# A change to a kernel

A Trainium2 kernel in raw Bass for eight cores. Each change is traced through the code before it is run; then its result is given, and at the end why.

## The reference

~~~python
import jax, jax.numpy as jnp
from jax import lax
import numpy as np
D_MODEL = 1024
BATCH = 4
SEQ = 8192
DEPTH = 1
DEC_BATCH = 16
DEC_SEQ = 64
PAST_LEN = 1024
CHUNK = 64
POOL_WINDOWS = (2, 4, 8, 16)
N_POOL_GROUPS = len(POOL_WINDOWS)
POOL_WIDTH = D_MODEL // 2
POOL_GROUP_DIM = POOL_WIDTH // N_POOL_GROUPS
POOL_HIST = max(POOL_WINDOWS) - 1
GMLP_CHUNK = 128
N_GMLP_HEADS = 4
GMLP_WIDTH = D_MODEL - POOL_WIDTH
GMLP_HEAD_DIM = GMLP_WIDTH // N_GMLP_HEADS
MIX_WIDTH = POOL_WIDTH + GMLP_WIDTH
IN_WIDTH = POOL_WIDTH + 2 * GMLP_WIDTH
D_FF = 4 * D_MODEL
EPS = 1e-6
kernel_name = "hymba_pool_gmlp_stream_step"
def _rmsnorm(x, g):
    xf = x.astype(jnp.float32)
    y = xf * lax.rsqrt(jnp.mean(xf * xf, axis=-1, keepdims=True) + EPS)
    return (y * g.astype(jnp.float32)).astype(x.dtype)
def _pool_mixer(a, hist, pos0, pool_w, pool_scale):
    B, T, _ = a.shape
    xc = jnp.concatenate([hist.astype(a.dtype), a], axis=1)
    cs = jnp.cumsum(xc.astype(jnp.float32), axis=1)
    cs0 = jnp.concatenate([jnp.zeros((B, 1, POOL_WIDTH), jnp.float32), cs], axis=1)
    pos = pos0 + jnp.arange(T)
    means = []
    for g, w in enumerate(POOL_WINDOWS):
        sl = slice(g * POOL_GROUP_DIM, (g + 1) * POOL_GROUP_DIM)
        s = cs0[:, POOL_HIST + 1:, sl] - cs0[:, POOL_HIST + 1 - w:POOL_HIST + 1 - w + T, sl]
        cnt = jnp.minimum(pos + 1, w).astype(jnp.float32)
        means.append(s / cnt[None, :, None])
    m = jnp.concatenate(means, axis=-1)
    d = (m - a.astype(jnp.float32)).astype(a.dtype)
    d = d.reshape(B, T, N_POOL_GROUPS, POOL_GROUP_DIM)
    out = jnp.einsum('btgc,gce->btge', d, pool_w).reshape(B, T, POOL_WIDTH) * pool_scale
    new_hist = xc[:, -POOL_HIST:]
    return out, new_hist
def _gmlp_gate(u, v, gmlp_ws, gmlp_b):
    B, T, _ = v.shape
    L = min(T, GMLP_CHUNK)
    idx = jnp.arange(L)
    mask = (idx[None, :] // CHUNK) <= (idx[:, None] // CHUNK)
    wsm = jnp.where(mask[None], gmlp_ws[:, :L, :L], jnp.zeros((), gmlp_ws.dtype))
    vr = v.reshape(B, T // L, L, N_GMLP_HEADS, GMLP_HEAD_DIM)
    mixed = jnp.einsum('gij,bnjgd->bnigd', wsm, vr)
    mixed = mixed + gmlp_b[:, :L].T[None, None, :, :, None]
    return u * mixed.reshape(B, T, GMLP_WIDTH)
def _layer(x, pool_hist, pos0, norm1_g, w_in, pool_w, pool_scale, gmlp_ws, gmlp_b,
           w_out, norm2_g, w_up, w_down):
    h = _rmsnorm(x, norm1_g)
    z = h @ w_in
    a = z[..., :POOL_WIDTH]
    u = jax.nn.gelu(z[..., POOL_WIDTH:POOL_WIDTH + GMLP_WIDTH])
    v = jax.nn.gelu(z[..., POOL_WIDTH + GMLP_WIDTH:])
    pool_out, new_hist = _pool_mixer(a, pool_hist, pos0, pool_w, pool_scale)
    gmlp_out = _gmlp_gate(u, v, gmlp_ws, gmlp_b)
    x = x + jnp.concatenate([pool_out, gmlp_out], axis=-1) @ w_out
    f = _rmsnorm(x, norm2_g) @ w_up
    x = x + jnp.square(jax.nn.relu(f)) @ w_down
    return x, new_hist, v
def setup_inputs(seed: int = 0) -> dict:
    key = jax.random.key(seed)
    ks = jax.random.split(key, 16)
    f32 = jnp.float32
    nrm = lambda k, s, sc: jax.random.normal(k, s, f32) * sc
    return {
        "x_prompt": nrm(ks[0], (BATCH, SEQ, D_MODEL), 1.0),
        "x_sample": nrm(ks[1], (DEC_BATCH, DEC_SEQ, D_MODEL), 1.0),
        "state_pool": nrm(ks[2], (DEPTH, DEC_BATCH, POOL_HIST, POOL_WIDTH), 1.0),
        "norm1_g": 1.0 + nrm(ks[3], (DEPTH, D_MODEL), 0.02),
        "w_in": nrm(ks[4], (DEPTH, D_MODEL, IN_WIDTH), D_MODEL ** -0.5),
        "pool_w": nrm(ks[5], (DEPTH, N_POOL_GROUPS, POOL_GROUP_DIM, POOL_GROUP_DIM), POOL_GROUP_DIM ** -0.5),
        "pool_scale": 1.0 + nrm(ks[6], (DEPTH, POOL_WIDTH), 0.1),
        "gmlp_ws": nrm(ks[7], (DEPTH, N_GMLP_HEADS, GMLP_CHUNK, GMLP_CHUNK), GMLP_CHUNK ** -0.5),
        "gmlp_b": 1.0 + nrm(ks[8], (DEPTH, N_GMLP_HEADS, GMLP_CHUNK), 0.1),
        "w_out": nrm(ks[9], (DEPTH, MIX_WIDTH, D_MODEL), MIX_WIDTH ** -0.5),
        "norm2_g": 1.0 + nrm(ks[10], (DEPTH, D_MODEL), 0.02),
        "w_up": nrm(ks[11], (DEPTH, D_MODEL, D_FF), D_MODEL ** -0.5),
        "w_down": nrm(ks[12], (DEPTH, D_FF, D_MODEL), D_FF ** -0.5),
        "normf_g": 1.0 + nrm(ks[13], (D_MODEL,), 0.02),
    }
def reference(x_prompt, x_sample, state_pool, norm1_g, w_in, pool_w, pool_scale, gmlp_ws,
              gmlp_b, w_out, norm2_g, w_up, w_down, normf_g):
    hp = x_prompt
    hs = x_sample
    pool_p, pool_s, v_s = [], [], []
    for l in range(DEPTH):
        zero_hist = jnp.zeros((hp.shape[0], POOL_HIST, POOL_WIDTH), hp.dtype)
        hp, nhp, _ = _layer(hp, zero_hist, 0, norm1_g[l], w_in[l], pool_w[l], pool_scale[l],
                            gmlp_ws[l], gmlp_b[l], w_out[l], norm2_g[l], w_up[l], w_down[l])
        hs, nhs, vs = _layer(hs, state_pool[l], PAST_LEN, norm1_g[l], w_in[l], pool_w[l],
                             pool_scale[l], gmlp_ws[l], gmlp_b[l], w_out[l], norm2_g[l],
                             w_up[l], w_down[l])
        pool_p.append(nhp)
        pool_s.append(nhs)
        v_s.append(vs)
    y_prompt = _rmsnorm(hp, normf_g)
    y_sample = _rmsnorm(hs, normf_g)
    state_pool_prompt = jnp.stack(pool_p, axis=0)
    state_pool_sample = jnp.stack(pool_s, axis=0)
    state_gmlp_v_sample = jnp.stack(v_s, axis=0)
    return (y_prompt, y_sample, state_pool_prompt, state_pool_sample, state_gmlp_v_sample)
~~~

## The kernel

This version passes the check below. Parts that the changes do not touch are left out, as marked.

~~~python
import contextlib
import numpy as np
import concourse.bass as bass
import concourse.mybir as mybir
from concourse.bass_utils import run_bass_kernel_spmd
F32 = mybir.dt.float32
BF16 = mybir.dt.bfloat16
AF = mybir.ActivationFunctionType
ALU = mybir.AluOpType
NCORES = 8
D = 1024
NTILES = 33
GROUPS = [(0, 3), (3, 2)] + [(5 + 4 * s, 4) for s in range(7)]
NG = len(GROUPS)
LAST = NG - 1
NXS = 9
AW = 560
NRING = 5
# ... lines 19 to 28 left out
class Prog:
# ... lines 30 to 39 left out
    def add(self, eng, fn, reads=(), writes=(), dma=None):
        waits = []
        for r in reads:
            w = self.lastw.get(r)
            if w is not None:
                waits.append(w)
        for wr in writes:
            w = self.lastw.get(wr)
            if w is not None:
                waits.append(w)
            waits.extend(self.readers.get(wr, ()))
        ch = self.engchan[eng] if dma is None else self.chan(dma, 16)
        ch.count += ch.inc
        ev = Ev(ch, ch.count)
        for r in reads:
            self.readers.setdefault(r, []).append(ev)
        for wr in writes:
            self.lastw[wr] = ev
            self.readers[wr] = []
        self.ops[eng].append((fn, waits, ch))
        return ev
    def emit(self, nc, es, final_waits=()):
        for ch in self.chans.values():
            ch.sem = es.enter_context(nc.semaphore(ch.name))
        block = es.enter_context(nc.Block())
        prog = self
        def run(engname, e, final=False):
            waited = {}
            pe_ch = prog.engchan["pe"]
            for fn, waits, chn in prog.ops[engname]:
# ... lines 70 to 75 left out
                for ch, v in need.items():
                    if waited.get(ch, 0) >= v:
                        continue
                    e.wait_ge(ch.sem, v)
                    waited[ch] = v
# ... lines 81 to 86 left out
        def _(e):
            run("pe", e)
        @block.scalar
        def _(e):
            run("act", e)
        @block.vector
        def _(e):
            run("dve", e)
        @block.gpsimd
        def _(e):
            run("pool", e)
        @block.sync
        def _(e):
            run("sp", e, final=True)
def build_nc():
    nc = bass.Bass("TRN2", target_bir_lowering=False)
    def din(name, shape, dt=F32):
# ... lines 104 to 111 stand in the diff
    w_au = din("w_au", [128, 8, 8, 128])
    w_v = din("w_v", [128, 8, 512])
    w_out = din("w_out", [2, 128, 8, 512])
    w_mlp = din("w_mlp", [16, 128, 8, 512])
    pool_wt = din("pool_wt", [128, 4, 128])
    pool_scale = din("pool_scale", [128, 4])
    gmlp_ws = din("gmlp_ws", [128, 4, 128])
    gmlp_b = din("gmlp_b", [4, 128])
    g1 = din("norm1_g", [D])
    g2 = din("norm2_g", [D])
    gf = din("normf_g", [D])
    ident = din("ident", [128, 128])
    invc = din("invc", [128, 64])
    yall = dout("yall", [NTILES * 128, D])
    spp = dout("spp", [128, 4, 15])
    sps = dout("sps", [128, 2, 4, 15])
# ... lines 128 to 133 stand in the diff
            return es.enter_context(nc.sbuf_tensor(name, list(shape), dt))
        XS = sb("XS", [128, NXS, D], F32)
        ST = sb("ST", [128, 32, 512], BF16)
        SB = sb("SB", [128, 16, 256], BF16)
        RING = [sb(f"RING{s}", [128, 8, 512], BF16) for s in range(NRING)]
        WAU = sb("WAU", [128, 8, 8, 128], BF16)
        WV = sb("WV", [128, 8, 512], BF16)
        H2T = sb("H2T", [128, 8, 512], BF16)
        HT = sb("HT", [128, 8, 528], BF16)
        A = sb("A", [128, 4, AW], F32)
        PQ = [sb(f"PQ{j}", [128, AW], F32) for j in range(2)]
        UT = sb("UT", [128, 4, 512], BF16)
        V = sb("V", [128, 4, 512], BF16)
# ... lines 147 to 154 left out
        WSMTS = sb("WSMTS", [128, 4, 128], BF16)
# ... lines 156 to 165 left out
        T0 = SB[:].rearrange("p k t -> p (k t)").rearrange("p (k t) -> p k t", t=512)
# ... lines 167 to 171 left out
        def bank(i):
            return ps[:, i, :]
        def bankbf(i):
            return ps[:, i, :].bitcast(BF16)
        def st_res(lo, hi):
            return [("ST", u) for u in range(lo // 128, (hi + 127) // 128)]
        T0R = [("SB", j) for j in range(8)]
# ... lines 179 to 183 left out
        def xap(i, n, c0=0, c1=D):
# ... lines 185 to 193 left out
        def ht_res(i, n):
            if i == 1:
                return [r for k in range(8) for r in st_res(6144 + k * 256 + n * 128, 6144 + k * 256 + (n + 1) * 128)]
# ... lines 197 to 200 left out
            return MIXP[:, k, t0:t1] if k < 4 else HT[:, k, 16 + t0:16 + t1]
        def mix_res(i, k):
            if i == 0:
                return st_res(k * 384, (k + 1) * 384)
            if i == 1:
                return st_res(8192 + k * 256, 8192 + (k + 1) * 256)
            return [("MIXP", k)] if k < 4 else [("HM", k, n) for n in range(4)]
        def h2t(i):
            return H2T1 if i == 1 else H2T
# ... lines 210 to 216 stand in the diff
            return [(16, 0, ntok(i))]
        def schedule(P, order, record):
            add = P.add
            st = {"wide": True, "front": 0, "up": 0, "hb": 0}
            fin = []
            hbs = {}
            ring_at = {k: n for n, k in enumerate(order)}
            loaded = set()
            def next_front():
                b = st["front"] % 8 if st["wide"] else 5 + st["front"] % 3
                st["front"] += 1
                return b
            def next_up():
                b = st["up"] % 5
                st["up"] += 1
                return b
            def next_hb():
# ... lines 234 to 259 stand in the diff
                if record:
# ... lines 261 to 272 stand in the diff
                                                  accum_out=SS[kind][0:np_, j:j + 1]),
                    reads=res, writes=[("SS", kind, j), "JUNK"])
            def rs(kind, j0, j1, np_=128):
                wr = lambda nm: [(nm, kind, j) for j in range(j0, j1)]
                S, R = SS[kind][0:np_, j0:j1], RS[kind][0:np_, j0:j1]
                add("pool", lambda e: e.tensor_scalar(out=S, in0=S, scalar1=EPS, scalar2=None, op0=ALU.add), writes=wr("SS"))
                add("pool", lambda e: e.tensor_tensor(out=R, in0=S, in1=MHALF[0:np_, 0:j1 - j0], op=ALU.pow),
                    reads=wr("SS") + ["MHALF"], writes=wr("RS"))
            def apply(kind, i, n, gb, gbres):
                hb = next_hb()
                hbs[(kind, i, n)] = hb
                add("dve", lambda e: e.scalar_tensor_tensor(out=HB[hb][:], in0=xap(i, n), scalar=RS[kind][:, n:n + 1], in1=gb[:],
                                                            op0=ALU.mult, op1=ALU.mult),
                    reads=[xres(i, n), ("RS", kind, n), gbres], writes=[("HB", hb)])
            def norm_T(src, res, dst, dst_res, np_=128):
                fb = next_front()
                def tr(e):
                    for k in range(8):
                        i_ = e.transpose(out=bankbf(fb)[:, k * 128:k * 128 + np_], in_=src[0:np_, k * 128:(k + 1) * 128],
# ... lines 292 to 298 left out
            def N1_sq(i, n):
                sq("1", n, xap(i, n), [xres(i, n)])
            def N1_apply(i, n):
                apply("1", i, n, G1B, "G1B")
            def N1_T(i, n):
                hb = hbs[("1", i, n)]
                norm_T(HB[hb], [("HB", hb)], ht(i)[:, :, n * 128:(n + 1) * 128], ht_res(i, n))
            def N2_sq(i, n):
                sq("2", n, xap(i, n), [xres(i, n)])
            def N2_apply(i, n):
                apply("2", i, n, G2B, "G2B")
            def N2_T(i, n):
                hb = hbs[("2", i, n)]
                norm_T(HB[hb], [("HB", hb)], h2t(i)[:, :, n * 128:(n + 1) * 128], h2_res(i, n))
            def load_x(i, n, eng="pool"):
# ... lines 314 to 316 left out
            def WI_au(i, m):
                fb = next_front()
                h0 = 16 if (i == 0 and m < 4) else 0
                T = ntok(i)
                H = ht(i)
                rd = [r for n in range(GROUPS[i][1]) for r in ht_res(i, n)]
                if h0:
                    rd = rd + ["HMh"]
                def mm(e):
                    for k in range(8):
                        rhs = HT[:, k, 0:16 + T] if h0 else H[:, k, 0:T]
                        i_ = e.matmul(bank(fb)[:, 0:h0 + T], lhsT=WAU[:, m, k, :], rhs=rhs, start=(k == 0), stop=(k == 7))
                    return i_
# ... lines 330 to 341 left out
            def WI_v(i, n):
                fb = next_front()
                H = ht(i)
                def mm(e):
                    for k in range(8):
                        i_ = e.matmul(bank(fb)[:, :], lhsT=H[:, k, n * 128:(n + 1) * 128], rhs=WV[:, k, :],
                                      start=(k == 0), stop=(k == 7))
                    return i_
# ... lines 350 to 358 left out
            def PL_pre(i):
                if i != LAST:
                    return
                for s in range(2):
                    c0 = 400 + 80 * s
# ... lines 364 to 367 left out
                for s in range(2):
                    c0 = 465 + 80 * s
                    fin.append(add("sp", lambda e, s=s, c0=c0: e.dma_start(out=sps[:, s], in_=A[:, :, c0:c0 + 15]),
                                   reads=Aall, dma=f"o_sps{s}"))
            def PL(i, g):
                W = AW if i == LAST else 16 + ntok(i)
                src = A[:, g, :]
                cur, curj = None, None
                sh = 1
                for lvl in range(g + 1):
                    dstj = lvl % 2
                    dst = PQ[dstj]
                    lo = 2 * sh - 1
                    base = src if lvl == 0 else cur
                    rd = [("A", g), ("Ah", g)] if lvl == 0 else [("PQ", 1 - dstj)]
# ... lines 383 to 398 left out
            def PL_post(i):
                if i < LAST:
                    T = ntok(i)
                    add("dve", lambda e: e.tensor_copy(out=A[:, :, 0:16], in_=A[:, :, T:T + 16]),
                        reads=[("A", g) for g in range(4)], writes=[("Ah", g) for g in range(4)])
            def gate(i, g):
                fb = next_front()
                nt = GROUPS[i][1]
                T = ntok(i)
                def mm(e):
                    for n in range(nt):
                        wm = WSMTS if (i == LAST and n == 3) else WSMT
                        i_ = e.matmul(bank(fb)[:, n * 128:(n + 1) * 128], lhsT=V[:, n, g * 128:(g + 1) * 128], rhs=wm[:, g, :],
                                      start=True, stop=True)
                    return i_
                add("pe", mm, reads=[("V", n) for n in range(nt)] + ["WSMTa", "WSMTb", "WSMTz"] +
                    (["WSMTS", ("WSMTSd", 0), ("WSMTSd", 1)] if i == LAST else []), writes=[("BANK", fb)])
                npr = nt - 1 if i == LAST else nt
                v3 = lambda a, b, c: bank(fb)[:, a:b].rearrange("p (n c) -> p n c", c=c)
                add("dve", lambda e: e.tensor_tensor(
                    out=v3(0, npr * 128, 128), in0=v3(0, npr * 128, 128),
                    in1=BB[:, g, :].unsqueeze(1).to_broadcast([128, npr, 128]), op=ALU.add),
                    reads=["BB"], writes=[("BANK", fb)])
                if npr < nt:
                    add("dve", lambda e: e.tensor_tensor(
                        out=v3(npr * 128, T, 64), in0=v3(npr * 128, T, 64),
                        in1=BB[:, g, 0:64].unsqueeze(1).to_broadcast([128, 2, 64]), op=ALU.add),
                        reads=["BB"], writes=[("BANK", fb)])
                add("dve", lambda e: e.tensor_tensor(out=mix(i, 4 + g, 0, T), in0=bank(fb)[:, 0:T], in1=UT[:, g, 0:T], op=ALU.mult),
                    reads=[("UT", g)], writes=[("BANK", fb)] + mix_res(i, 4 + g))
            def WO(i, n, hh):
                fb = next_front()
                if i < 2:
# ... lines 432 to 438 stand in the diff
                                      start=(k == 0), stop=(k == 7))
                    return i_
                add("pe", mm, reads=[r for k in range(8) for r in mix_res(i, k)] + wr, writes=[("BANK", fb)])
                x = xap(i, n, hh * 512, (hh + 1) * 512)
                add("dve", lambda e: e.tensor_tensor(out=x, in0=bank(fb)[:, :], in1=x, op=ALU.add),
                    writes=[("BANK", fb), xres(i, n)])
                if i >= 2 and n == GROUPS[i][1] - 1:
                    ring_done(("wo", hh, i))
            def fold(hh, g):
                W = T0 if hh == 0 else T1
                wr = T0R[g:g + 1] if hh == 0 else st_res(12288 + g * 512, 12288 + (g + 1) * 512)
                fb = next_front()
                add("pe", lambda e: e.matmul(bank(fb)[:, :], lhsT=PWT[:, g, :], rhs=W[:, g, :], start=True, stop=True),
                    reads=[("PWT", g)] + wr, writes=[("BANK", fb)])
                add("act", lambda e: e.activation(out=W[:, g, :], in_=bank(fb)[:, :], func=AF.Copy),
                    writes=[("BANK", fb)] + wr)
            def spare(n):
                fb = next_front()
                def mm(e):
                    for k in range(n):
                        i_ = e.matmul(bank(fb)[:, :], lhsT=WSMTS[:, 0, :], rhs=WSMTS[:].rearrange("p g c -> p (g c)"), start=True, stop=True)
                    return i_
                add("pe", mm, reads=["WSMTS"], writes=[("BANK", fb)])
            HID = (lambda j, t0, t1: STF[:, j * 384 + t0:j * 384 + t1], lambda j, t0, t1: STF[:, 6144 + j * 256 + t0:6144 + j * 256 + t1])
            def hid_res(h, j):
                return st_res(j * 384, (j + 1) * 384) if h == 0 else st_res(6144 + j * 256, 6144 + (j + 1) * 256)
            def pair_UP(q, mm_, j, h):
                s = ring_use(("raw", q))
                ub = next_up()
                T = ntok(h)
                HX = h2t(h)
                o = HID[h](j, 0, T)
                def mm(e):
                    for k in range(8):
# ... lines 473 to 479 stand in the diff
            def pair_DN(q, hh, j0, h, n):
                s = ring_use(("raw", q))
                ub = next_up()
                def mm(e):
                    for kk in range(8):
# ... lines 485 to 502 stand in the diff
                s = ring_use(("up", q, i))
                ub = next_up()
                def mm(e):
                    for k in range(8):
# ... lines 507 to 519 stand in the diff
                    [r for k in range(k0, k0 + 4) for r in st_res(k * 512 + rb * 256, k * 512 + (rb + 1) * 256)]
            def ssum(a, b, op, dst, j):
                (aa, ar), (ba, br) = qblk(*a, j), qblk(*b, j)
                oa, orr = (SB[:, j * 4:j * 4 + 4, :], [("SB", 2 * j), ("SB", 2 * j + 1)]) if dst == "SB" else (aa, ar)
                add("dve", lambda e: e.tensor_tensor(out=oa, in0=aa, in1=ba, op=op), reads=ar + br, writes=orr)
            OPER = {1: (0, 0), 2: "SB", 3: (0, 0), 4: (1, 1), 5: "SB", 6: (1, 0), 7: (0, 1)}
            POST = {3: [(0, 1, ALU.add), (1, 1, ALU.add)], 4: [(1, 0, ALU.add)], 5: [(0, 0, ALU.subtract), (0, 1, ALU.add)],
                    7: [(0, 0, ALU.add)], 2: [(1, 0, ALU.add), (1, 1, ALU.subtract)], 1: [(0, 0, ALU.add)],
                    6: [(1, 1, ALU.add)]}
            CONT = {7: 4, 6: 1}
            dnbank = {}
            def DN(i, M, c, n):
                key = ("dn", M, c, i)
                s = ring_use(key)
                if c == 0:
                    dnbank[(M, n)] = dnbank[(CONT[M], n)] if M in CONT else next_up()
                ub = dnbank[(M, n)]
                op = OPER[M]
                k0 = c * 8
                if op == "SB":
                    lh = lambda kk: SB[:, k0 + kk, n * 128:(n + 1) * 128]
                    rd = [("SB", j) for j in range(c * 4, c * 4 + 4)]
                else:
                    rb, kb = op
                    t0 = rb * 256 + n * 128
                    lh = lambda kk: ST[:, kb * 16 + k0 + kk, t0:t0 + 128]
                    rd = [r for kk in range(8) for r in st_res((kb * 16 + k0 + kk) * 512 + t0, (kb * 16 + k0 + kk) * 512 + t0 + 128)]
                def mm(e):
                    for kk in range(8):
                        i_ = e.matmul(bank(ub)[:, :], lhsT=lh(kk), rhs=RING[s][:, kk, :],
# ... lines 550 to 556 stand in the diff
                    for (rb, hh, op_) in POST[M]:
                        x = xap(i, rb * 2 + n, hh * 512, (hh + 1) * 512)
                        add("dve", lambda e, x=x, op_=op_: e.tensor_tensor(out=x, in0=x, in1=bank(ub)[:, :], op=op_),
                            writes=[("BANK", ub), xres(i, rb * 2 + n)])
            def final_sq(i, n):
                sq("f", n, xap(i, n), [xres(i, n)])
            def final_rs(n0, n1):
                rs("f", n0, n1)
            def final_out(i, n, eng="pool", parts=1):
                t = GROUPS[i][0] + n
                w = D // parts
                out = [("XO", slot_x(i, n), p_) for p_ in range(parts)] if parts > 1 else [xres(i, n)]
                for p_ in range(parts):
                    c0, c1 = p_ * w, (p_ + 1) * w
                    x = xap(i, n, c0, c1)
                    add("dve", lambda e, x=x, c0=c0, c1=c1: e.scalar_tensor_tensor(
# ... lines 573 to 607 left out
            rs("1", 0, 1)
            N1_apply(0, 0)
            norm_T(HB[hb_h], [("HB", hb_h)], HT[:, :, 0:16], ["HMh"], 16)
            for n in range(1, 3):
                N1_sq(0, n)
                rs("1", n, n + 1)
                N1_apply(0, n)
                N1_T(0, n - 1)
            N1_T(0, 2)
            for j in range(2):
                add("pool", lambda e, j=j: e.dma_start(out=WV[:, 4 * j:4 * j + 4], in_=w_v[:, 4 * j:4 * j + 4]),
                    writes=[("WV", j)], dma=f"wv{j}")
            add("pool", lambda e: e.dma_start(out=WSMT[0:64], in_=gmlp_ws[0:64]), writes=["WSMTa"], dma="su8")
            add("pool", lambda e: e.dma_start(out=WSMT[64:128, :, 64:128], in_=gmlp_ws[64:128, :, 64:128]),
                writes=["WSMTb"], dma="su9")
# ... lines 623 to 630 stand in the diff
                    N1_sq(1, m - 4)
                    rs("1", m - 4, m - 3)
            PL(0, 0)
            PL(0, 1)
            for n in range(2):
                N1_apply(1, n)
                N1_T(1, n)
            for g in range(2, 4):
                PL(0, g)
            PL_post(0)
            for m in range(4):
                WI_au(1, m)
            for n in range(3):
                WI_v(0, n)
# ... lines 645 to 698 left out
            for c in range(2):
                uq = [2 * c, 2 * c + 1, 2 * c + 4, 2 * c + 5]
                main, sides = [], {}
# ... lines 702 to 742 left out
                else:
# ... lines 744 to 749 left out
                    for hh in range(2):
                        for n in range(4):
                            side(15 + hh * 4 + n, L(WO, 2, n, hh))
                    for n in range(4):
                        side(21 + n, L(N2_sq, 2, n))
                    side(23, L(rs, "2", 0, 2))
                    side(25, L(rs, "2", 2, 4))
                    for n in range(4):
                        side(nup + 2 + n, L(N2_apply, 2, n))
                        side(nup + 4 + n, L(N2_T, 2, n))
                    for n in range(3):
                        side(nup + 16 + n, L(final_sq, 0, n))
                    side(nup + 18, L(final_rs, 0, 3))
                    for n in range(3):
                        side(nup + 19, L(final_out, 0, n))
                run(main, sides)
# ... lines 766 to 834 stand in the diff
        schedule(Prog(), order, True)
        P = Prog()
        fin = schedule(P, order, False)
        P.emit(nc, es, final_waits=fin)
    return nc
_NC_CACHE = {}
def kernel(x_prompt, x_sample, state_pool, norm1_g, w_in, pool_w, pool_scale, gmlp_ws, gmlp_b,
           w_out, norm2_g, w_up, w_down, normf_g):
    f32 = np.float32
# ... lines 844 to 846 left out
    B, S, _ = x_prompt.shape
# ... lines 848 to 888 left out
    res = run_bass_kernel_spmd(nc, in_maps, core_ids=list(range(NCORES)))
    rs = res.results
# ... lines 891 to 905 left out
~~~

## The check

Each version is built for the chip and then run in the instruction-level simulator with its race detector on. The run must end, and the outputs must be finite and agree with the reference within bounds. A version can fail by a data race, a semaphore race, a deadlock, NaN or inf, wrong values, a read of memory that it has not written, or a refusal by the build. The simulator fills memory that was never written with NaN and refuses most reads of bytes that still belong to an earlier tile.

## Change 1, to the kernel above

~~~diff
--- before.py
+++ after.py
@@ -104,8 +104,8 @@
         return nc.dram_tensor(name, list(shape), dt, kind="ExternalInput").ap()
     def dout(name, shape, dt=F32):
         return nc.dram_tensor(name, list(shape), dt, kind="ExternalOutput").ap()
-    def scratch(name):
-        return nc.dram_tensor(name, [128, 8, 512], BF16, kind="Internal").ap()
+    def scratch(name, k=8):
+        return nc.dram_tensor(name, [128, k, 512], BF16, kind="Internal").ap()
     xall = din("xall", [NTILES * 128, D])
     xh = din("xh", [16, D])
     hist = din("hist", [128, 4, 2, 15])
@@ -128,6 +128,7 @@
     vs = dout("vs", [128, 512])
     SCR = {("up", q): scratch(f"scr_up{q}") for q in range(8)}
     SCR.update({("dn", M, c): scratch(f"scr_dn{M}_{c}") for M in range(1, 8) for c in range(2)})
+    SCR.update({("um", M, q): scratch(f"scr_um{M}_{q}", 4) for M in range(1, 8) for q in range(4)})
     SCR.update({("wo", hh): scratch(f"scr_wo{hh}") for hh in range(2)})
     with contextlib.ExitStack() as es:
         def sb(name, shape, dt):
@@ -210,7 +211,8 @@
         def h2_res(i, n):
             if i == 1:
                 return [r for k in range(8) for r in st_res(10240 + k * 256 + n * 128, 10240 + k * 256 + (n + 1) * 128)]
-            return [("H2T", n)]
+            return [("H2T", n, kh) for kh in range(2)]
+        EX = [SB[:].rearrange("p k t -> p (k t)")[:, v * 1024:(v + 1) * 1024].rearrange("p (k t) -> p k t", t=256) for v in range(3)]
         def segs(i):
             if i == LAST:
                 return [(16, 0, 384), (416, 384, 64), (496, 448, 64)]
@@ -234,26 +236,39 @@
                 j = st["hb"] % 3
                 st["hb"] += 1
                 return j
-            def ring_load(at):
-                if at >= len(order):
+            def rgr(s):
+                return [("RING", s, 0), ("RING", s, 1)]
+            def halves(key):
+                return 1 if key[0] == "um" else 2
+            pos, owner = {}, {}
+            for key in order:
+                p_ = len(owner)
+                pos[key] = p_
+                for x in range(halves(key)):
+                    owner[p_ + x] = key
+            freed = set(range(-2 * NRING, 0))
+            def ring_load(key):
+                if key in loaded or any(pos[key] + x - 2 * NRING not in freed for x in range(halves(key))):
                     return
-                key = order[at]
-                s = at % NRING
+                s, h = pos[key] // 2 % NRING, pos[key] % 2
                 loaded.add(key)
+                src = key[:-1]
                 if key[0] == "raw":
                     q = key[1]
-                    add("pool", lambda e: e.dma_start(out=RING[s][:], in_=w_mlp[q]), writes=[("RING", s)], dma=f"ringc{s}")
+                    add("pool", lambda e: e.dma_start(out=RING[s][:], in_=w_mlp[q]), writes=rgr(s), dma=f"ringc{s}")
+                elif key[0] == "um":
+                    add("sp", lambda e: e.dma_start(out=RING[s][:, 4 * h:4 * h + 4], in_=SCR[src]),
+                        reads=[("SCR", src)], writes=[("RING", s, h)], dma=f"ringh{s}_{h}")
                 else:
-                    src = key[:-1]
                     add("sp", lambda e: e.dma_start(out=RING[s][:], in_=SCR[src]),
-                        reads=[("SCR", src)], writes=[("RING", s)], dma=f"ring{s}")
+                        reads=[("SCR", src)], writes=rgr(s), dma=f"ring{s}")
             def raw_store(at):
                 if at < 0 or at >= len(order) or order[at][0] != "raw":
                     return
-                q, s = order[at][1], at % NRING
+                q, s = order[at][1], pos[order[at]] // 2 % NRING
                 dst = ("up", q) if q < 8 else ("dn", 2, q - 8) if q in (8, 9) else ("dn", 5, q - 14) if q in (14, 15) else None
                 if dst is not None:
-                    scr_store(dst, RING[s][:], [("RING", s)], f"scrstc{s}", "pool")
+                    scr_store(dst, RING[s][:], rgr(s), f"scrstc{s}", "pool")
             def scr_store(key, ap, res, dma, eng="sp"):
                 add(eng, lambda e: e.dma_start(out=SCR[key], in_=ap), reads=res, writes=[("SCR", key)], dma=dma)
             def ring_use(key):
@@ -261,12 +276,17 @@
                     if key not in ring_at:
                         ring_at[key] = len(order)
                         order.append(key)
-                    return 0
+                    return 0 if halves(key) == 2 else (0, 0)
                 assert key in loaded, key
-                return ring_at[key] % NRING
+                s = pos[key] // 2 % NRING
+                return s if halves(key) == 2 else (s, pos[key] % 2)
             def ring_done(key):
                 if not record:
-                    ring_load(ring_at[key] + NRING)
+                    for x in range(halves(key)):
+                        freed.add(pos[key] + x)
+                    for x in range(halves(key)):
+                        if pos[key] + x + 2 * NRING in owner:
+                            ring_load(owner[pos[key] + x + 2 * NRING])
                     raw_store(ring_at[key] + 1)
             def sq(kind, j, ap, res, np_=128):
                 add("act", lambda e: e.activation(out=JUNK[0:np_], in_=ap, func=AF.Square, scale=1.0 / 32,
@@ -432,7 +452,7 @@
                     W, wr = (T0, T0R) if hh == 0 else (T1, T1R)
                 else:
                     s = ring_use(("wo", hh, i))
-                    W, wr = RING[s], [("RING", s)]
+                    W, wr = RING[s], rgr(s)
                 def mm(e):
                     for k in range(8):
                         i_ = e.matmul(bank(fb)[:, :], lhsT=mix(i, k, n * 128, (n + 1) * 128), rhs=W[:, k, :],
@@ -473,7 +493,7 @@
                         i_ = e.matmul(bank(ub)[:, 0:T], lhsT=RING[s][:, k, mm_ * 128:(mm_ + 1) * 128], rhs=HX[:, k, 0:T],
                                       start=(k == 0), stop=(k == 7))
                     return i_
-                add("pe", mm, reads=[r for n in range(GROUPS[h][1]) for r in h2_res(h, n)] + [("RING", s)], writes=[("BANK", ub)])
+                add("pe", mm, reads=[r for n in range(GROUPS[h][1]) for r in h2_res(h, n)] + rgr(s), writes=[("BANK", ub)])
                 add("act", lambda e: e.activation(out=o, in_=bank(ub)[:, 0:T], func=AF.Relu),
                     writes=[("BANK", ub)] + hid_res(h, j))
                 add("dve", lambda e: e.tensor_tensor(out=o, in0=o, in1=o, op=ALU.mult), writes=hid_res(h, j))
@@ -485,18 +505,18 @@
                         i_ = e.matmul(bank(ub)[:, :], lhsT=HID[h](j0 + kk, n * 128, (n + 1) * 128), rhs=RING[s][:, kk, :],
                                       start=(kk == 0), stop=(kk == 7))
                     return i_
-                add("pe", mm, reads=[r for kk in range(8) for r in hid_res(h, j0 + kk)] + [("RING", s)], writes=[("BANK", ub)])
+                add("pe", mm, reads=[r for kk in range(8) for r in hid_res(h, j0 + kk)] + rgr(s), writes=[("BANK", ub)])
                 x = xap(h, n, hh * 512, (hh + 1) * 512)
                 add("dve", lambda e: e.tensor_tensor(out=x, in0=bank(ub)[:, :], in1=x, op=ALU.add),
                     writes=[("BANK", ub), xres(h, n)])
             def wsum(M, c, qa, qb, op, dst):
                 sa, sb_ = ring_use(("raw", qa)), ring_use(("raw", qb))
                 if dst is None:
-                    o, wr, ch = RING[sa], [("RING", sa)], f"scrst{sa}"
+                    o, wr, ch = RING[sa], rgr(sa), f"scrst{sa}"
                 else:
                     o, wr, ch = (T0, T0R, "scrstw0") if dst == 0 else (T1, T1R, "scrstw1")
                 add("dve", lambda e: e.tensor_tensor(out=o[:], in0=RING[sa][:], in1=RING[sb_][:], op=op),
-                    reads=[("RING", sa), ("RING", sb_)], writes=wr)
+                    reads=rgr(sa) + rgr(sb_), writes=wr)
                 scr_store(("dn", M, c), o[:], wr, ch)
             def UP(i, m):
                 q = m // 4
@@ -507,13 +527,100 @@
                         i_ = e.matmul(bank(ub)[:, :], lhsT=RING[s][:, k, (m % 4) * 128:(m % 4 + 1) * 128], rhs=H2T[:, k, :],
                                       start=(k == 0), stop=(k == 7))
                     return i_
-                add("pe", mm, reads=[("H2T", n) for n in range(4)] + [("RING", s)], writes=[("BANK", ub)])
+                add("pe", mm, reads=[r for n in range(4) for r in h2_res(i, n)] + rgr(s), writes=[("BANK", ub)])
                 rr = st_res(m * 512, (m + 1) * 512)
                 add("act", lambda e: e.activation(out=ST[:, m, :], in_=bank(ub)[:, :], func=AF.Relu),
                     writes=[("BANK", ub)] + rr)
                 add("dve", lambda e: e.tensor_tensor(out=ST[:, m, :], in0=ST[:, m, :], in1=ST[:, m, :], op=ALU.mult), writes=rr)
-                if m % 4 == 3:
-                    ring_done(("up", q, i))
+            def usum(q):
+                ka, kb = ("up", q, 2), ("up", q + 4, 2)
+                sa, sb_ = ring_use(ka), ring_use(kb)
+                RA, RB = RING[sa], RING[sb_]
+                ra, rb = rgr(sa), rgr(sb_)
+                vr = [("V", n) for n in range(4)]
+                add("dve", lambda e: e.tensor_tensor(out=T0[:], in0=RA[:], in1=RB[:], op=ALU.add), reads=ra + rb, writes=T0R)
+                add("dve", lambda e: e.tensor_tensor(out=V[:], in0=RA[:, 0:4, :], in1=RB[:, 4:8, :], op=ALU.add),
+                    reads=ra[0:1] + rb[1:2], writes=vr)
+                add("dve", lambda e: e.tensor_tensor(out=RA[:, 4:8, :], in0=RA[:, 4:8, :], in1=RA[:, 0:4, :], op=ALU.subtract),
+                    reads=ra[0:1], writes=ra[1:2])
+                scr_store(("um", 4, q), RA[:, 4:8], ra[1:2], f"scrum3_{sa}")
+                add("dve", lambda e: e.tensor_tensor(out=RB[:, 0:4, :], in0=RB[:, 0:4, :], in1=RB[:, 4:8, :], op=ALU.subtract),
+                    reads=rb[1:2], writes=rb[0:1])
+                scr_store(("um", 3, q), RB[:, 0:4], rb[0:1], f"scrum4_{sb_}")
+                add("dve", lambda e: e.tensor_scalar(out=RA[:, 0:4, :], in0=RA[:, 0:4, :], scalar1=-1.0, scalar2=None, op0=ALU.mult), writes=ra[0:1])
+                scr_store(("um", 2, q), RA[:, 0:4], ra[0:1], f"scrum5_{sa}")
+                add("dve", lambda e: e.tensor_scalar(out=RB[:, 4:8, :], in0=RB[:, 4:8, :], scalar1=-1.0, scalar2=None, op0=ALU.mult), writes=rb[1:2])
+                scr_store(("um", 5, q), RB[:, 4:8], rb[1:2], f"scrum6_{sb_}")
+                ring_done(ka)
+                ring_done(kb)
+                scr_store(("um", 7, q), T0[:, 4:8], T0R[4:8], "scrum0", "pool")
+                scr_store(("um", 6, q), T0[:, 0:4], T0R[0:4], "scrum1", "pool")
+                scr_store(("um", 1, q), V[:], vr, "scrum2", "pool")
+            def hq(rb, kh):
+                return H2T[:, kh * 4:kh * 4 + 4, rb * 256:(rb + 1) * 256], [("H2T", n, kh) for n in (2 * rb, 2 * rb + 1)]
+            def esum(j, v):
+                (a11, r11), (a12, r12), (a21, r21), (a22, r22) = hq(0, 0), hq(0, 1), hq(1, 0), hq(1, 1)
+                ew = lambda v: [("SB", 2 * v), ("SB", 2 * v + 1)]
+                o, x, y, op, rd, wr = ((EX[2], a11, a12, ALU.add, r11 + r12, ew(2)), (EX[1], a21, a22, ALU.add, r21 + r22, ew(1)),
+                                       (EX[0], a11, a22, ALU.add, r11 + r22, ew(0)), (a12, a12, a22, ALU.subtract, r22, r12),
+                                       (a21, a21, a11, ALU.subtract, r11, r21))[v]
+                add("dve", lambda e: e.tensor_tensor(out=o, in0=x, in1=y, op=op), reads=rd, writes=wr)
+            def uprod(i, b, M, op, res, ub, first, last):
+                key = ("um", M, b // 2, i)
+                c0 = (b % 2) * 256
+                s, h = ring_use(key)
+                def mm(e):
+                    for u in range(2):
+                        for k in range(4):
+                            i_ = e.matmul(bank(ub)[:, u * 256:(u + 1) * 256], lhsT=RING[s][:, h * 4 + k, c0 + u * 128:c0 + (u + 1) * 128],
+                                          rhs=op[:, k, :], start=(first and k == 0 and u == 0), stop=(last and k == 3), skip_group_check=True)
+                    return i_
+                add("pe", mm, reads=res + [("RING", s, h)], writes=[("BANK", ub)])
+                if b % 2 == 1:
+                    ring_done(key)
+            def US1(i, b):
+                p11, p22 = b % 2, 2 + b % 2
+                uprod(i, b, 4, *hq(1, 1), p11, True, False)
+                uprod(i, b, 3, *hq(0, 0), p22, True, False)
+                add("act", lambda e: e.activation(out=PQ[b % 2][:, 0:512], in_=bank(p22), func=AF.Copy),
+                    writes=[("BANK", p22), ("PQ", b % 2)])
+                add("dve", lambda e: e.tensor_tensor(out=PQ[b % 2][:, 0:512], in0=bank(p11), in1=PQ[b % 2][:, 0:512], op=ALU.add),
+                    writes=[("BANK", p11), ("PQ", b % 2)])
+            def crow(b, hh, rb):
+                m = hh * 16 + 2 * b
+                return ST[:, m:m + 2, rb * 256:(rb + 1) * 256], [r for k in (m, m + 1) for r in st_res(k * 512 + rb * 256, k * 512 + (rb + 1) * 256)]
+            def v2(ap):
+                return ap.rearrange("p (u t) -> p u t", t=256)
+            def US2(i, b):
+                p11, p22 = b % 2, 2 + b % 2
+                uprod(i, b, 5, EX[2], [("SB", 4), ("SB", 5)], p11, False, False)
+                uprod(i, b, 2, EX[1], [("SB", 2), ("SB", 3)], p22, False, False)
+                for hh, rb, pb in ((1, 0, p11), (0, 1, p22)):
+                    o, orr = crow(b, hh, rb)
+                    add("dve", lambda e, o=o, pb=pb: e.tensor_tensor(out=o, in0=v2(PQ[b % 2][:, 0:512]), in1=v2(bank(pb)), op=ALU.subtract),
+                        reads=[("PQ", b % 2)], writes=[("BANK", pb)] + orr)
+            def US3(i, b):
+                p11, p22 = b % 2, 2 + b % 2
+                uprod(i, b, 7, *hq(0, 1), p11, False, True)
+                uprod(i, b, 6, *hq(1, 0), p22, False, True)
+                uprod(i, b, 1, EX[0], [("SB", 0), ("SB", 1)], 4, True, True)
+                add("act", lambda e: e.activation(out=PQ[b % 2][:, 0:512], in_=bank(4), func=AF.Copy),
+                    writes=[("BANK", 4), ("PQ", b % 2)])
+                for hh, rb, pb in ((0, 0, p11), (1, 1, p22)):
+                    o, orr = crow(b, hh, rb)
+                    add("dve", lambda e, o=o, pb=pb: e.tensor_tensor(out=o, in0=v2(bank(pb)), in1=v2(PQ[b % 2][:, 0:512]), op=ALU.add),
+                        reads=[("PQ", b % 2)], writes=[("BANK", pb)] + orr)
+                m = 16 + 2 * b
+                add("act", lambda e: e.activation(out=ST[:, m:m + 2, :], in_=ST[:, m:m + 2, :], func=AF.Relu),
+                    writes=st_res(m * 512, (m + 2) * 512))
+            def USQ(b):
+                m = 2 * b
+                add("dve", lambda e: e.scalar_tensor_tensor(out=ST[:, m:m + 2, :], in0=ST[:, m:m + 2, :], scalar=0.0, in1=ST[:, m:m + 2, :],
+                                                            op0=ALU.max, op1=ALU.mult),
+                    writes=st_res(m * 512, (m + 2) * 512))
+                m2 = 16 + 2 * b
+                add("act", lambda e: e.activation(out=ST[:, m2:m2 + 2, :], in_=ST[:, m2:m2 + 2, :], func=AF.Square),
+                    writes=st_res(m2 * 512, (m2 + 2) * 512))
             def qblk(rb, kb, j):
                 k0 = kb * 16 + j * 4
                 return ST[:, k0:k0 + 4, rb * 256:(rb + 1) * 256], \
@@ -550,7 +657,7 @@
                                       start=(c == 0 and kk == 0 and M not in CONT), stop=(c == 1 and kk == 7),
                                       skip_group_check=(M in CONT))
                     return i_
-                add("pe", mm, reads=rd + [("RING", s)], writes=[("BANK", ub)])
+                add("pe", mm, reads=rd + rgr(s), writes=[("BANK", ub)])
                 if n == 1:
                     ring_done(key)
                 if c == 1:
@@ -623,8 +730,8 @@
             for hh, (W, wr) in enumerate(((T0, T0R), (T1, T1R))):
                 add("pool", lambda e, hh=hh, W=W: e.dma_start(out=W, in_=w_out[hh]), writes=wr, dma=f"wout{hh}")
             if not record:
-                for at in range(NRING):
-                    ring_load(at)
+                for key in order[0:NRING]:
+                    ring_load(key)
             for m in range(8):
                 WI_au(0, m)
                 if m in (4, 5):
@@ -766,69 +873,92 @@
             for i in range(2, NG):
                 j = i + 1
                 main, sides = [], {}
+                plain = i == 2
                 side = lambda k, *fs: sides.setdefault(k, []).extend(fs)
-                for m in range(32):
-                    main.append(L(UP, i, m))
+                if plain:
+                    for p_ in range(4):
+                        for m in list(range(4 * p_, 4 * p_ + 4)) + list(range(16 + 4 * p_, 20 + 4 * p_)):
+                            main.append(L(UP, i, m))
+                else:
+                    for b in range(8):
+                        main.append(L(US2, i, b))
+                        if b:
+                            side(len(main) - 1, L(USQ, b - 1))
+                        if b < 7:
+                            main.append(L(US1, i, b + 1))
+                        main.append(L(US3, i, b))
+                    side(len(main) - 1, L(USQ, 7))
+                d0 = len(main)
+                main.append(lambda: st.update(up=0))
                 for M in (3, 4, 5, 7, 2):
                     for c in range(2):
                         for n in range(2):
                             main.append(L(DN, i, M, c, n))
-                if i < LAST:
-                    for M in (1, 6):
+                for M in (1, 6):
+                    for n in range(2):
                         for c in range(2):
-                            for n in range(2):
-                                main.append(L(DN, i, M, c, n))
-                else:
-                    for M in (1, 6):
-                        for n in range(2):
-                            for c in range(2):
-                                main.append(L(DN, i, M, c, n))
-                prev = [(0, 0), (0, 1), (0, 2), (1, 0), (1, 1)] if i == 2 else [(i - 1, n) for n in range(4)]
-                if i == 2:
+                            main.append(L(DN, i, M, c, n))
+                if plain:
                     side(0, *[L(final_sq, 1, n) for n in range(2)], L(final_rs, 0, 2))
                     side(2, *[L(final_out, 1, n) for n in range(2)])
+                    for n in range(4):
+                        side(2, L(load_x, j, n))
+                    tn = dict(sq=range(12, 16), ap=range(18, 22), tr=range(20, 24), v=range(38, 42), au=range(30, 38), pl=(34, 35, 36, 37))
                 else:
-                    side(0, L(final_sq, i - 1, 0), L(final_sq, i - 1, 1), L(final_rs, 0, 2))
-                    side(1, L(final_sq, i - 1, 2), L(final_sq, i - 1, 3), L(final_rs, 2, 4))
-                    for n in range(4):
-                        side(2 + n // 2, L(final_out, i - 1, n))
+                    for n in (2, 3):
+                        side(n - 2, L(final_sq, i - 1, n), L(final_rs, n, n + 1))
+                    side(1, L(final_out, i - 1, 2))
+                    if j < NG:
+                        for n in range(1, 4):
+                            side((0, 2, 5)[n - 1], L(load_x, j, n))
+                    side(6, L(final_out, i - 1, 3))
+                    tn = dict(sq=(1, 4, 6, 10), ap=(3, 6, 9, 12), tr=(5, 8, 11, 14), v=(7, 10, 13, 18), au=(15, 16, 17, 17, 19, 20, 21, 22), pl=(18, 18, 21, 22))
+                d = lambda k: d0 + 1 + k
                 for t in range(4):
-                    side(16 + 4 * t + 3, L(ssum, (0, 0), (0, 1), ALU.add, "SB", t))
-                    side(32 + t, L(ssum, (0, 1), (1, 1), ALU.subtract, None, t))
-                    side(43 + t // 2, L(ssum, (1, 0), (1, 1), ALU.add, "SB", t))
-                    side(46 + t // 2, L(ssum, (1, 0), (0, 0), ALU.subtract, None, t))
-                    side(48 + t // 2, L(ssum, (0, 0), (1, 1), ALU.add, None, t))
+                    if plain:
+                        side(8 * t + 7, L(usum, t))
+                    side(d(1 + t), L(ssum, (0, 0), (0, 1), ALU.add, "SB", t))
+                    side(d(6 + t), L(ssum, (0, 1), (1, 1), ALU.subtract, None, t))
+                    side(d(11 + t // 2), L(ssum, (1, 0), (1, 1), ALU.add, "SB", t))
+                    side(d(14 + t // 2), L(ssum, (1, 0), (0, 0), ALU.subtract, None, t))
+                    side(d(16 + t // 2), L(ssum, (0, 0), (1, 1), ALU.add, None, t))
+                if i < LAST:
+                    if i + 2 < NG:
+                        side(d(4), L(load_x, i + 2, 0))
+                    for n in range(2):
+                        side(d(21 + 2 * n), L(final_sq, i, n), L(final_rs, n, n + 1))
+                        side(d(24 + 2 * n), L(final_out, i, n))
                 if j < NG:
                     for n in range(4):
-                        side(6, L(load_x, j, n))
-                        side(17 + n, L(N1_sq, j, n))
-                        side(21 + n, L(N1_apply, j, n))
-                        side(23 + n, L(N1_T, j, n))
-                    side(18, L(rs, "1", 0, 2))
-                    side(20, L(rs, "1", 2, 4))
+                        side(tn["sq"][n], L(N1_sq, j, n), L(rs, "1", n, n + 1))
+                        side(tn["ap"][n], L(N1_apply, j, n))
+                        side(tn["tr"][n], L(N1_T, j, n))
+                        side(tn["v"][n], L(WI_v, j, n))
                     for m in range(8):
-                        side(27 + m, L(WI_au, j, m))
-                    for n in range(4):
-                        side(35 + n, L(WI_v, j, n))
-                    side(31, L(PL_pre, j))
+                        side(tn["au"][m], L(WI_au, j, m))
+                    side(tn["pl"][0], L(PL_pre, j))
                     for g in range(4):
-                        side(31 + g, L(PL, j, g))
-                        side(39 + g // 2, L(gate, j, g))
-                    side(35, L(PL_post, j))
+                        side(tn["pl"][g], L(PL, j, g))
+                    side(tn["pl"][3], L(PL_post, j))
+                    w0 = 13 if plain else 10
+                    for g in range(4):
+                        side(d(w0 - 4 + g // 2), L(gate, j, g))
                     for hh in range(2):
                         for n in range(4):
-                            side(43 + hh * 4 + n, L(WO, j, n, hh))
+                            side(d(w0 + hh * 4 + n), L(WO, j, n, hh))
                     for n in range(4):
-                        side(48 + n, L(N2_sq, j, n))
-                        side(53 + n, L(N2_apply, j, n))
-                        side(55 + n, L(N2_T, j, n))
-                    side(49, L(rs, "2", 0, 2))
-                    side(51, L(rs, "2", 2, 4))
+                        side(d(w0 + 4 + n), L(N2_sq, j, n), L(rs, "2", n, n + 1))
+                        side(d(w0 + 6 + n), L(N2_apply, j, n))
+                        side(d(w0 + 8 + n), L(N2_T, j, n))
+                    side(d(w0 + 11), L(esum, j, 0))
+                    side(d(w0 + 12), L(esum, j, 1), L(esum, j, 2))
+                    side(d(w0 + 13), L(esum, j, 3), L(esum, j, 4))
+                    side(d(26), L(US1, j, 0))
                 else:
-                    for k, n in ((53, 0), (55, 1), (57, 2)):
-                        side(k, L(final_sq, i, n), L(final_rs, n, n + 1))
-                        side(k + 2, L(final_out, i, n, "sp"))
-                    side(59, L(final_sq, i, 3), L(final_rs, 3, 4), L(final_out, i, 3, "sp", 2))
+                    for k, n in ((21, 0), (23, 1), (25, 2)):
+                        side(d(k), L(final_sq, i, n), L(final_rs, n, n + 1))
+                        side(d(k + 2), L(final_out, i, n, "sp"))
+                    side(d(27), L(final_sq, i, 3), L(final_rs, 3, 4), L(final_out, i, 3, "sp", 2))
                 run(main, sides)
             return fin
         order = []
~~~

### Trace

1. Hunks in order.
- `scratch` takes `k`. 28 DRAM scratches `("um", M, q)` of [128,4,512] are added.
- `h2_res` splits H2T by k half. `EX` puts three [128,4,256] views over SB.
- The ring is counted in 10 half slots (`pos`, `owner`, `freed`), with resources `("RING", s, 0/1)` and channels `ringh{s}_{h}`.
- `WO`, `pair_UP`, `pair_DN`, `wsum`, `UP` and `DN` use `rgr(s)`. The release in `UP` moves to `usum`.
- New: `usum`, `esum`, `uprod`, `US1`, `US2`, `US3`, `USQ`, on banks 0-4, PQ, V, SB, H2T and ST.
- The initial ring loads go by key. The loop over groups 2..8 is rescheduled.

2. Algebra. Call the weight blocks A11=`RA[:,0:4]`, A12=`RA[:,4:8]`, A21=`RB[:,0:4]`, A22=`RB[:,4:8]`. The H blocks are B11=hq(0,0), B21=hq(0,1), B12=hq(1,0), B22=hq(1,1).
- `usum` stores um7=A12+A22, um6=A11+A21, um1=A11+A22, um4=A12-A11, um3=A21-A22, um2=-A11, um5=-A22. Each in-place subtraction precedes the negation of its operand, and T0 and V are computed before both.
- `US1` gives PQ = um3·B11 + um4·B22.
- `US2` output for (hh=1, rb=0) is PQ - p11 = um3·B11 + A22(B11+B21) = A21B11+A22B21, correct. For (0,1) it is um4·B22 + A11(B12+B22) = A11B12+A12B22, correct.
- `US3`: p11 = (A12-A11)B22 - A22(B11+B21) + (A12+A22)(B21-B22) = A12B21 - A11B22 - A22B11 - A22B22. Adding um1·(B11+B22) leaves A11B11+A12B21, correct.
- p22 likewise reduces to A21B12+A22B22.
- Row index: `m = hh*16 + 2*b`, with q=b//2 and c0=(b%2)*256, equals 4q+2(b%2)+u. Correct.

3. `esum` order: v=0 and v=1 read a12 and a21 before v=3 and v=4 overwrite them. v=0,1,2 run at d(w0+11), d(w0+12), and v=3,4 at d(w0+13). N2_T of tile 3 is at d(w0+11), appended before `esum`. EX[v] covers columns 1024v..1024v+1023, which is SB resources 2v and 2v+1, the names used. Closed.

4. Does DN still need SB when EX is written? M=2 reads SB at DN positions 16..19; with w0=10 `esum` starts at 21, with w0=13 at 24. The next SB write is `ssum` at d(1), after US3(7). EX therefore lives through all US2 and US3 calls.

5. Side convention. `run` is left out. The passing code placed `ssum` t at `16 + 4 * t + 3`, exactly the index of the UP that makes its last row, so sides follow main[k]. USQ(7) after US3(7) fits that.

6. Does PL clobber PQ between US1(b) and US2(b)? Main indices are US2(b)=3b, US1(b+1)=3b+1, US3(b)=3b+2, ending with US2(7)=21 and US3(7)=22. PL runs after 18, 21 and 22.
- After 18, US2(6) has read PQ0 and US1(7) (index 19) has not yet filled PQ1.
- After 21, US2(7) has read PQ1; US3(7) then writes it afresh.
- After 22 nothing is live.
The three places are exactly the free ones.

7. PSUM bits. `start=(first and k == 0 and u == 0)`: the Trainium skill (PSUM page) says this clears the whole bank's bits in the written quadrants. u=1, k=0 then overwrites columns 256..511 and sets them. US2 and US3 accumulate with no start. PQ reads the partial sum in mid group, which that page permits when synchronised; the `("BANK", p)` writes order PE, ACT and DVE. `stop` has no hardware effect, and the group check is skipped; whether a reader check exists in the simulator is not printed.

8. Banks in DN after `up=0`: M3 0,1; M4 2,3; M5 4,0; M7 2,3 continued; M2 1,2; M1 3,4; M6 3,4 continued. US1(j,0) at d(26) takes 0 and 2, whose posts ended by DN position 19. US1(1) takes 1 and 3 after M6. US3 uses 4 after M6. The continued banks are not disturbed.

9. Ring halves. Per q there are seven half units; four q give 28, even, so later full keys stay aligned. The first um key comes at d(26), after both M6 keys. With q base p, US1 of the next q needs p+7,p+8, requiring p-3,p-2, freed at the previous odd US3. US2 needs p+9,p+10, requiring p-1 and p; p is freed by US1 odd. US3 needs p+11..p+13, requiring p+1..p+3, freed by US1 and US2 odd. The assertion holds. At i=2 `UP` holds two full slots until `usum` at 8t+7, and the next pair is among the three others. For M1 and M6, n outside c holds both c slots, four in all at the most.

10. Who writes um scratch before it is read? `usum(3)` is at index 31; the first um load is triggered when the key ten halves earlier is done, late in i=2's DN. `reads=[("SCR", src)]` with src=("um",M,q) matches the store's name.

11. Shared semaphores. The DMA page of the Trainium skill warns against two in-flight DMAs on one semaphore. `scrum0`..`scrum2`: the next `usum` DVE write to T0 or V waits on the earlier store's reader event, and the next store waits on that write. `scrum3_{sa}`..`scrum6_{sb_}`: the same slot is stored again only after a reload that waited on the store. `ringh` has the same reuse chain. Closed.

12. V and T0 at i=2: `usum` ends at 31, WI_v(3) starts at 38. Gates at d(9), index 42, follow WI_v at 41. In later groups WI_v at 7,10,13,18 follows N1_T at 5,8,11,14; WI_au starts at 15, after the last transpose; gates wait until d(6).

13. HB has three slots: N1_apply(3) at 12 reuses the slot transposed at 5. In N2 at d(w0+8), N2_T(0) is appended before N2_apply(2). At i=2 the same holds at 20. Closed.

14. X slots, assuming tile mod 9 (`slot_x` is left out). Load (j,1) replaces (i-1,0), output at the prior d(24). (j,2) replaces (i-1,1), output at d(26). (j,3) at 5 replaces (i-1,2), output at 1. (i+2,0) at d(4) replaces (i-1,3), output at 6. At i=2, tiles 9..12 and 13 replace 0..3 and 4, output by side 2.

15. final_sq(i,0) at d(21): its last contribution is M1 n=0 c=1 at DN position 21. n=1 is at 23. Tiles 2 and 3 need M6, ending at 25 and 27; they are handled at the next group or, for LAST, at 25 and 27.

16. `ssum` into SB at d(11),d(12): M5 c=1 reads SB 8..15 up to position 11, the second half is written at 12. (0,1) is changed at d(6..9), after the SB sum and before M7 at 12. (0,0) changes at d(16), after (1,0)-(0,0) at d(14),(15).

17. Squares. `USQ` gives max(x,0)·x for the low rows; the high rows get Relu in US3, then Square. USQ(b-1) follows US3(b-1) in every trip. DVE ops have one PSUM input at most, and GpSimd gets none.

18. Deadlock: every wait in `add` names an earlier added op and the new code adds none outside it, so no cycle arises. The new channels number about 29; the existing total cannot be formed.

19. Weighing. No ordering, algebra or aliasing fault was found. The remaining doubts are extra bf16 rounding in the summed operands against unseen bounds, and partial-sum reads before `stop`. The riskiest access is PL's reuse of PQ during the US phase, closed by `pl=(18, 18, 21, 22)`. The forecast is a pass.

Verdict before the run: it passes the check (chance of passing: 84 in 100).

### Result

The version passed the check.

## Why change 1 passed

A near version gave wrong values:

~~~text
output 0 (4, 8192, 1024): relative error 5.028e-01 (under 2e-2 is asked for); farthest at (0, 6135, 622): 2.4412126541137695 for -0.8720929026603699
output 1 (16, 64, 1024): relative error 5.930e-01 (under 2e-2 is asked for); farthest at (2, 23, 897): 0.36415305733680725 for 3.2068657875061035
output 2 (1, 4, 15, 512): relative error 2.369e-03 (under 2e-2 is asked for); farthest at (0, 3, 13, 359): -1.067366123199463 for -1.0774537324905396
output 3 (1, 16, 15, 512): relative error 2.353e-03 (under 2e-2 is asked for); farthest at (0, 7, 13, 321): 1.0268703699111938 for 1.016323447227478
[cut]
~~~

From that version to this one:

~~~diff
--- before.py
+++ after.py
@@ -574,5 +574,5 @@
                         for k in range(4):
                             i_ = e.matmul(bank(ub)[:, u * 256:(u + 1) * 256], lhsT=RING[s][:, h * 4 + k, c0 + u * 128:c0 + (u + 1) * 128],
-                                          rhs=op[:, k, :], start=(first and k == 0), stop=(last and k == 3), skip_group_check=True)
+                                          rhs=op[:, k, :], start=(first and k == 0 and u == 0), stop=(last and k == 3), skip_group_check=True)
                     return i_
                 add("pe", mm, reads=res + [("RING", s, h)], writes=[("BANK", ub)])
~~~

The easiest place to break is PSUM's written bits in `uprod`. It fills one bank in two halves: `u=0` writes columns 0..255 and `u=1` writes columns 256..511. `US1` opens the bank, then `US2` and `US3` add to the same bank with `first` False. The Trainium skill's PSUM page gives the rule: a starting matmul clears the written bits of the whole 2 KiB bank, not the data, and a later non-starting matmul overwrites where the bit is clear.

With `start=(first and k == 0 and u == 0)` the only clear comes before anything is written. At `u=1, k=0` the bits of columns 256..511 are clear, so that matmul overwrites and sets them.

The near version's `start=(first and k == 0)` cleared again at `u=1`. The bits of columns 0..255 were lost, and the first um5 or um2 matmul of `US2` replaced the um4 or um3 product there. Bank 4 was spared, since one call opens and finishes its product.

The message fits. Outputs 0 and 1, which pass through the MLP, were off by 5.028e-01 and 5.930e-01. The pool histories, taken before it, stayed near 2.4e-03. Every value in the printed part of the message is finite, as expected when only a term is missing.

On a chip. No chip run of this version is shown, and a pass in the simulator leaves that open.

The trace in hindsight. The forecast was right. Step 7 decided it, with the bank-wide clear and the overwrite at `u=1`; step 2's algebra recounts correctly.

Step 6 is false in "The three places are exactly the free ones": both PQ buffers are free after every `US2(b)`, at 0, 3, 6, ..., 21, and after 22. The chosen places are still safe.

Step 7 is false in "US2 and US3 accumulate with no start": `US3` passes `4, True, True` for um1, so it starts bank 4. The words hold only for banks 0..3.

The pass settles step 19's doubts about bf16 rounding and about reading partial sums before `stop`. Step 5 inferred the left-out `run`, and step 14 assumed the left-out `slot_x`.

To carry over. Where several matmul groups share one PSUM bank and quadrant in disjoint columns and later calls add to them, check that only the first matmul issued in that bank and quadrant carries `start`. A second start loses the other columns' sums only if something accumulates there afterwards.
